# A change to a kernel

A Trainium2 kernel in raw Bass. Each change is traced through the code before it is run; then its result is given, and at the end why.

## The inputs

From the reference program:

~~~python
D_MODEL = 1024
BATCH = 1
SEQ = 1024
DEPTH = 1
DEC_BATCH = 8
DEC_SEQ = 16
PAST_LEN = 256
CHUNK = 64
HEAD_DIM = 64
ATTN_SCALE = HEAD_DIM ** -0.5
NEG_INF = -1e30
EPS = 1e-6
A_HEADS = 8
A_WIDTH = A_HEADS * HEAD_DIM
A_BACK_CHUNKS = 8
A_PAST = A_BACK_CHUNKS * CHUNK
A_BAND = (A_BACK_CHUNKS + 1) * CHUNK
REL_CLIP = 256
REL_SIZE = (CHUNK - 1) + REL_CLIP + 1
B_HEADS = 8
B_KV_HEADS = 2
B_GROUP = B_HEADS // B_KV_HEADS
B_WIDTH = B_HEADS * HEAD_DIM
B_KV_WIDTH = B_KV_HEADS * HEAD_DIM
B_WINDOW = 128
B_BACK_CHUNKS = B_WINDOW // CHUNK
B_PAST = B_BACK_CHUNKS * CHUNK
B_BAND = (B_BACK_CHUNKS + 1) * CHUNK
MIX_WIDTH = A_WIDTH + B_WIDTH
IN_WIDTH = 3 * A_WIDTH + B_WIDTH + 2 * B_KV_WIDTH
PEER_HEADS = 8
N_KEYS = 128
N_EXPERTS = N_KEYS * N_KEYS
PEER_TOPK = 16
D_KEY = 256
D_HALF = D_KEY // 2
PEER_BLOCK = 128
kernel_name = "hymba_chunk_band_swa_peer_stream_step"
_drawn_inputs = setup_inputs
def setup_inputs(seed: int = 0) -> dict:
    key = jax.random.key(seed)
    ks = jax.random.split(key, 20)
    f32 = jnp.float32
    la = min(A_PAST, PAST_LEN)
    lb = min(B_WINDOW, PAST_LEN)
    def nrm(k, shape, scale):
        return jax.random.normal(k, shape, f32) * scale
    return {
        "x_prompt": nrm(ks[0], (BATCH, SEQ, D_MODEL), 1.0),
        "x_sample": nrm(ks[1], (DEC_BATCH, DEC_SEQ, D_MODEL), 1.0),
        "cache_a_k": nrm(ks[2], (DEPTH, DEC_BATCH, la, A_HEADS, HEAD_DIM), 1.0),
        "cache_a_v": nrm(ks[3], (DEPTH, DEC_BATCH, la, A_HEADS, HEAD_DIM), 1.0),
        "cache_b_k": nrm(ks[4], (DEPTH, DEC_BATCH, lb, B_KV_HEADS, HEAD_DIM), 1.0),
        "cache_b_v": nrm(ks[5], (DEPTH, DEC_BATCH, lb, B_KV_HEADS, HEAD_DIM), 1.0),
        "norm1_g": 1.0 + nrm(ks[6], (DEPTH, D_MODEL), 0.02),
        "w_in": nrm(ks[7], (DEPTH, D_MODEL, IN_WIDTH), D_MODEL ** -0.5),
        "rel_bias": nrm(ks[8], (DEPTH, A_HEADS, REL_SIZE), 0.1),
        "sinks": nrm(ks[9], (DEPTH, B_HEADS), 0.5),
        "out_norm_a_g": 1.0 + nrm(ks[10], (DEPTH, A_WIDTH), 0.02),
        "out_norm_b_g": 1.0 + nrm(ks[11], (DEPTH, B_WIDTH), 0.02),
        "w_out": nrm(ks[12], (DEPTH, MIX_WIDTH, D_MODEL), MIX_WIDTH ** -0.5),
        "norm2_g": 1.0 + nrm(ks[13], (DEPTH, D_MODEL), 0.02),
        "w_query": nrm(ks[14], (DEPTH, D_MODEL, PEER_HEADS * D_KEY), D_MODEL ** -0.5),
        "sub_keys": nrm(ks[15], (DEPTH, PEER_HEADS, 2, N_KEYS, D_HALF), D_HALF ** -0.5),
        "expert_u": nrm(ks[16], (DEPTH, N_EXPERTS, D_MODEL), D_MODEL ** -0.5),
        "expert_v": nrm(ks[17], (DEPTH, N_EXPERTS, D_MODEL), PEER_HEADS ** -0.5),
        "norm_f_g": 1.0 + nrm(ks[18], (D_MODEL,), 0.02),
    }
def setup_inputs(seed=0):
    import zlib
    import numpy as np
    out = dict(_drawn_inputs(seed))
    spreads = {}
    factors = {'out_norm_a_g': 9.629, 'out_norm_b_g': 9.61, 'norm2_g': 8.95, 'norm_f_g': 8.414}
    for name, (base, spread) in spreads.items():
        noise = np.random.default_rng([zlib.crc32(name.encode()), seed]).standard_normal(out[name].shape)
        drawn = base * np.exp(spread * noise) if base else spread * noise
        out[name] = __import__('jax').numpy.asarray(drawn.astype(out[name].dtype))
    for name, factor in factors.items():
        out[name] = (out[name] * factor).astype(out[name].dtype)
    return out
~~~

## The kernel

This version passes the check below. Parts that the changes do not touch are left out, as marked.

~~~python
import concourse.bass as bass
from concourse import mybir
from concourse.alu_op_type import AluOpType as ALU
# ... lines 4 to 9 stand in the diff
D = 1024
KD = D // P
HD = 64
H = 8
AW = H * HD
NT_PROMPT = 8
NT = 9
W_IN = 3 * AW + AW + 4 * HD
A_BLK = 5
A_KEYS = A_BLK * P
B_KEYS = 2 * P
# ... lines 21 to 23 left out
CB = 128
EPS = 1e-6
SCALE = HD ** -0.5
NEG = -1e30
LOWEST = -3.0e38
NKEYS = 128
TOPK = 16
ROWS = [TOPK // (i + 1) for i in range(TOPK)]
# ... lines 32 to 53 stand in the diff
TILE_PARTS = item_parts(15)
class Chain:
    def __init__(self, eng, sem):
        self.eng, self.sem, self.n = eng, sem, 0
    def restart(self):
        self.settle()
        self.eng.sem_clear(self.sem)
        self.n = 0
    def mark(self, ins):
        ins.then_inc(self.sem, 1)
        self.n += 1
    def pass_on(self):
        self.eng.sem_inc(self.sem, 1)
        self.n += 1
        self.settle()
    def settle(self):
        self.eng.wait_ge(self.sem, self.n)
# ... lines 71 to 83 left out
def build(nc, ins, outs):
    (x_prompt, x_sample, ckT, cv, ckbT, cvb, g1, w_in, bias_a, bias_b, bias_sa, bias_sb, sinks, sink_rows,
     g_ab, w_out, g2, w_query, subk, experts, gf) = ins
    (y_p, y_s, ak_p, av_p, bk_p, bv_p, ak_s, av_s, bk_s, bv_s) = outs
    h_dram = nc.dram_tensor("h_scratch", (NT * P, D), F32, kind="Internal").ap()
    ctx = ExitStack()
    with ctx:
        def sem(name):
            return ctx.enter_context(nc.semaphore(name))
        PS = ctx.enter_context(nc.psum_tensor("PS", [P, 8, 512], F32))
        ident_t = ctx.enter_context(nc.sbuf_tensor("ident", [P, P], F32))
        ident = ident_t[:, :]
        eps = ctx.enter_context(nc.sbuf_tensor("eps", [P, 1], F32))[:, :]
        arena_t = ctx.enter_context(nc.sbuf_tensor("arena", [P, ARENA], F32))
# ... lines 98 to 100 left out
        def carve(*shape):
            n = 1
            for s in shape:
                n *= s
            v = arena_t[:, top[0]:top[0] + n]
            top[0] += n
            assert top[0] <= ARENA, top[0]
            if len(shape) == 2:
                v = v.rearrange("p (a b) -> p a b", a=shape[0])
            return v
        w_in_sb = carve(KD, W_IN)
        w_query_sb = arena_t[:, 0:KD * 2048].rearrange("p (a b) -> p a b", a=KD)
        subk_sb = arena_t[:, KD * 2048:KD * 2048 + 16 * P].rearrange("p (a b) -> p a b", a=16)
# ... lines 114 to 165 left out
        S_BANK = (0, 1)
        S_OWN = 2
        PT_BANK = (3, 4)
        PT_OWN = 5
        OA_BANK = 6
        OB_BANK = 5
        UNIT = 7
# ... lines 173 to 231 left out
        with nc.Block() as block:
            @block.sync
            def _(sp):
# ... lines 235 to 242 left out
                sp.dma_start(sink_sb[:, 0:H], sinks[0:1, :].broadcast_to([P, H])).then_inc(const_in, 16)
                sp.dma_start(sink_sb[:, H:H + 1], sink_rows).then_inc(const_in, 16)
# ... lines 245 to 249 left out
                def store_h(t, p):
                    sp.wait_ge(h_ready, 2 * t + 2 + CREDIT)
                    sp.dma_start(h_dram[bass.ds(t * P, P), :], x_sb[p]).then_inc(h_stored, 16)
                    sp.wait_ge(h_stored, 16 * t + 16)
                with sp.Fori(0, 2) as i:
                    for p in range(2):
                        sp.sem_inc(z_free, 1)
# ... lines 257 to 259 left out
                for t in range(4, NT_PROMPT):
# ... lines 261 to 263 left out
                    sp.dma_start(ak_p[rows, :], z[:, AW:2 * AW]).then_inc(kv_stored, 16)
                    sp.dma_start(av_p[rows, :], z[:, VA]).then_inc(kv_stored, 16)
# ... lines 266 to 460 left out
            def _(dve):
# ... lines 462 to 548 left out
                def collect(b):
                    fr = bass.ds(b * FR, FR)
                    dve.wait_ge(doT_psum, b + 1)
                    oa = PS[:, 6, :].rearrange("p (j c) -> p j c", j=4)
                    ob = PS[:, 7, 0:P].rearrange("p (n g f) -> p n g f", n=2, g=4)
                    dve.tensor_copy(xT[0:64, 0:4, fr], oa[0:64, :, 0:FR]).then_inc(doT_ready, 1)
                    dve.tensor_copy(xT[64:P, 0:4, fr], oa[64:P, :, FR:2 * FR]).then_inc(doT_ready, 1)
                    dve.tensor_copy(xT[0:64, 4:8, fr], ob[0:64, 0]).then_inc(doT_ready, 1)
                    dve.tensor_copy(xT[64:P, 4:8, fr], ob[64:P, 1]).then_inc(doT_ready, 1)
                def stream(b, p, first=False, last=False):
                    cols = (slice(0, CA + FR), slice(CA + FR, CA + FR + CB + FR))
                    for g, (bias, floor) in enumerate(((bias_sa_sb, LOWEST), (bias_sb_sb, sink_sb[:, H:H + 1]))):
                        dve.wait_ge(ds_psum, 2 * b + g + 1 + CREDIT)
# ... lines 562 to 580 left out
                    for g in range(2):
                        dve.tensor_scalar(sc[p][:, cols[g]], sc[p][:, cols[g]], rcp_s[p][:, g:g + 1], None,
                                          ALU.mult).then_inc(dp_ready, 1)
                    ch.restart()
                dve.wait_ge(qkT_ready, 4 * NT_PROMPT + 4)
# ... lines 586 to 601 left out
            def _(pe):
                def tr(bank, k, src):
                    return pe.transpose(PS[:, bank, k * P:(k + 1) * P], src, ident)
                def piece(t, k):
                    if k < 2:
# ... lines 607 to 610 left out
                        for j in range(4):
                            mm = tr(UNIT, j, xn[:, (4 * k + j) * P:(4 * k + j + 1) * P])
                        mm.then_inc(xT_psum, 1)
# ... lines 614 to 621 left out
                    for j in range(KD):
                        mm = pe.matmul(PS[:, UNIT, 0:w], xT[:, j, :], w_in_sb[:, j, 512 * c:512 * c + w],
                                       start=(j == 0), stop=(j == KD - 1))
                    mm.then_inc(proj_psum, 1)
                def turn_qk(t):
                    pe.wait_ge(z_ready, 5 * t + 4)
                    for bank, z0, n in ((0, 0, 4), (2, 3 * AW, 4), (1, AW, 4), (3, 4 * AW, 1)):
                        for k in range(n):
                            mm = tr(bank, k, z[:, z0 + k * P:z0 + (k + 1) * P])
                        mm.then_inc(qkT_psum, 1)
                def scores(t, n):
# ... lines 633 to 635 left out
                    if n < H:
                        rows = slice(64 * (n % 2), 64 * (n % 2) + 64)
                        mm = pe.matmul(PS[:, S_BANK[q], :], qT[rows, n // 2, :], k_win[rows, n // 2, 0:4 * P],
# ... lines 639 to 641 left out
                        mm = pe.matmul(PS[:, S_OWN, 0:P], qT[rows, n // 2, :], k_win[rows, n // 2, 4 * P:A_KEYS],
                                       start=True, stop=True)
                    else:
                        kv, g = (n - H) // 4, (n - H) % 4
                        rows = slice(64 * kv, 64 * kv + 64)
                        mm = pe.matmul(PS[:, S_BANK[q], 0:B_KEYS], qT[rows, 4 + g, :], kb_win[rows, :],
                                       start=True, stop=True)
                    mm.then_inc(s_psum, 1)
                def turn(t, n):
# ... lines 651 to 654 left out
                    for k in range(A_BLK if n < H else 2):
                        if k == 4 and n:
                            pe.wait_ge(pT_ready, TILE_PARTS * t + item_parts(n - 1) - 1)
                        mm = tr(PT_BANK[q] if k < 4 else PT_OWN, k % 4, sc[q][:, k * P:(k + 1) * P])
                    mm.then_inc(pT_psum, 1)
                def weigh(t, n):
                    pe.wait_ge(pT_ready, TILE_PARTS * t + item_parts(n))
                    if n < H:
                        cols = slice(n * HD, min(n + 2, H) * HD)
                        for k in range(A_BLK):
                            mm = pe.matmul(PS[:, OA_BANK, cols], pT[n % 2][:, k, :],
                                           v_win[:, k, cols], start=(k == 0), stop=(k == A_BLK - 1))
                    else:
                        h = n - H
                        kv = h // 4
                        for k in range(2):
                            mm = pe.matmul(PS[:, OB_BANK, h * HD:(h + 1) * HD], pT[n % 2][:, k, :],
                                           vb_win[:, k, kv * HD:(kv + 1) * HD], start=(k == 0), stop=(k == 1))
                    mm.then_inc(o_psum, 1)
                def out_project(t, next_t):
                    pe.wait_ge(on_ready, 2 * t + 2)
                    for k in range(KD):
                        mm = tr(4 + k // 4, k % 4, o_sb[:, k * P:(k + 1) * P])
                    mm.then_inc(oT_psum, 1)
                    pe.wait_ge(oT_ready, t + 1)
                    for c in range(2):
                        if c:
                            pe.wait_ge(z_ready, 5 * next_t + 5)
                        for k in range(KD):
                            mm = pe.matmul(PS[:, 6 + c, :], oT[:, k, :], w_out_sb[:, k, 512 * c:512 * c + 512],
                                           start=(k == 0), stop=(k == KD - 1))
                        mm.then_inc(wo_psum, 1)
# ... lines 687 to 690 left out
                with pe.Fori(0, NT_PROMPT) as t:
# ... lines 692 to 694 left out
                    pe.wait_ge(shifted, t + 1 + CREDIT)
                    pe.wait_ge(h_ready, 2 * t + CREDIT)
# ... lines 697 to 709 left out
                def stream_scores(b, p, i):
# ... lines 711 to 713 left out
                    for keys, rhs in ((slice(0, CA), lambda j: ckT_sb[p][:, j, :]),
                                      (slice(CA, CA + FR), lambda j: k_win[:, j, new])):
                        for j in range(4):
                            mm = pe.matmul(PS[:, p, keys], qx_sb[p][:, j * P:(j + 1) * P], rhs(j),
                                           start=(j == 0), stop=(j == 3))
                    mm.then_inc(ds_psum, 1)
# ... lines 720 to 722 left out
                def stream_values(b, p, i):
                    pe.wait_ge(cache_v_in[p], 64 * i + 64)
                    pe.wait_ge(dp_ready, 2 * b + 2)
                    pe.wait_ge(dpT_ready, 4 * b + CREDIT)
# ... lines 727 to 732 left out
                    pe.wait_ge(dpT_ready, 4 * b + 4 + CREDIT)
                    pe.wait_ge(doT_ready, 4 * b + CREDIT)
# ... lines 735 to 743 left out
                pe.wait_ge(qkT_ready, 4 * NT_PROMPT + 4)
                stream_scores(0, 0, 0)
                pe.wait_ge(h_ready, 2 * NT_PROMPT + CREDIT)
# ... lines 747 to 751 left out
                stream_scores(7, 1, 3)
                stream_values(6, 0, 3)
                stream_values(7, 1, 3)
                pe.wait_ge(doT_ready, 4 * STREAMS + CREDIT)
                for k in range(KD):
                    mm = tr(k // 4, k % 4, xT[:, k, :])
                mm.then_inc(do_psum, 1)
# ... lines 759 to 776 stand in the diff
        cand = carve(H, CAND)
        expert_of = carve(H, CAND)
        c_left = carve(CAND)
        fv = carve(H, TOPK)
# ... lines 781 to 846 stand in the diff
                sp.dma_start(hb[0], h_dram[0:P, :]).then_inc(h_in[0], 16)
# ... lines 848 to 964 stand in the diff
                    ch.mark(dve.match_replace(left, values[:, 0:8], src, LOWEST))
                    ch.mark(dve.max_index(idx[:, 0:8], values[:, 0:8], src))
                    ch.settle()
# ... lines 968 to 986 stand in the diff
                        si4 = si.rearrange("p (h two) k -> p h two k", two=2)
                        sv4 = sv.rearrange("p (h two) k -> p h two k", two=2)
                        ch.mark(dve.tensor_scalar(si4[:, hs, 0, :], si4[:, hs, 0, :], float(NKEYS), None, ALU.mult))
                        ch.settle()
                        at = 0
                        for i, w in enumerate(ROWS):
                            if w == 1 and i and ROWS[i - 1] == 1:
                                continue
                            m = ROWS.count(1) if w == 1 else 1
                            for dst, v4 in ((cand, sv4), (expert_of, si4)):
# ... lines 997 to 999 left out
                                else:
                                    a = v4[:, hs, 0, i:i + 1].broadcast_to([P, QSP, w])
                                    b = v4[:, hs, 1, 0:w]
                                ch.mark(dve.tensor_tensor(dst[:, hs, at:at + w * m], a, b, ALU.add))
                            at += w * m
                        assert at == CAND
                        ch.settle()
                        for h in range(QSP * k, QSP * (k + 1)):
# ... lines 1008 to 1013 stand in the diff
                        for h in range(QSP):
                            ch.mark(dve.tensor_tensor(
                                oh[:, h], rank.unsqueeze(1).broadcast_to([P, TOPK, CAND]),
                                fi[:, QSP * k + h, :].unsqueeze(2).broadcast_to([P, TOPK, CAND]), ALU.is_equal))
                        ch.settle()
                        for h in range(QSP):
                            ch.mark(dve.tensor_tensor(
# ... lines 1021 to 1103 stand in the diff
    import concourse.bacc as bacc
    from concourse import mybir as mb
    from concourse.bass_utils import run_bass_kernel_spmd as run
    rel = np.asarray(rel_bias)[0]
    dist = 512 + np.arange(128)[:, None] - np.arange(640)[None, :]
    bias_a = rel[:, np.clip(dist, -63, 256) + 63].transpose(1, 0, 2)
    dist_s = 256 + np.arange(16)[:, None] - np.arange(272)[None, :]
    bias_sa = rel[:, np.clip(dist_s, -63, 256) + 63].reshape(128, 272)
# ... lines 1112 to 1144 left out
    for name, a in arrays.items():
        a = np.ascontiguousarray(a)
        sent[f"in_{name}"] = a
        ins.append(nc.dram_tensor(f"in_{name}", a.shape, mb.dt.from_np(a.dtype), kind="ExternalInput").ap())
# ... lines 1149 to 1156 left out
~~~

## The check

Each version is built for the chip and then run in the instruction-level simulator with its race detector on. The run must end, and the outputs must be finite and agree with the reference within bounds. A version can fail by a data race, a semaphore race, a deadlock, NaN or inf, wrong values, a read of memory that it has not written, or a refusal by the build. The simulator fills memory that was never written with NaN and refuses most reads of bytes that still belong to an earlier tile.

## Change 1, to the kernel above

~~~diff
--- before.py
+++ after.py
@@ -4,6 +4,7 @@
 from contextlib import ExitStack
 F32 = mybir.dt.float32
 U32 = mybir.dt.uint32
+BF16 = mybir.dt.bfloat16
 ACT = mybir.ActivationFunctionType
 AX_X = mybir.AxisListType.X
 P = 128
@@ -32,22 +33,26 @@
 CAND = sum(ROWS)
 SLOTS = H * TOPK
 RING = 8
-GROUP = 2
 QSP = 2
-PARTS = 16
-PER_PART = SLOTS // PARTS
-PAIRS = H // QSP
-AHEAD = 4
-ROUTE_AT = {4: [("keys", 0)], 5: [("halves", 0)], 6: [("keys", 1), ("sums", 0)], 7: [("halves", 1)],
-            8: [("keys", 2), ("experts", 0)], 9: [("halves", 2)], 10: [("keys", 3), ("sums", 1)],
-            11: [("halves", 3)], 12: [("experts", 1), ("sums", 2)], 13: [("experts", 2)],
-            14: [("sums", 3)], 15: [("experts", 3), ("gates", 0, PAIRS)]}
-FIRST = [("keys", 0), ("halves", 0), ("keys", 1), ("sums", 0), ("experts", 0), ("gates", 0, 1), ("keys", 2),
-         ("halves", 1), ("sums", 1), ("keys", 3), ("experts", 1), ("gates", 1, 1), 0, ("halves", 2),
-         ("sums", 2), ("experts", 2), ("gates", 2, 1), 1, ("halves", 3), ("sums", 3), ("experts", 3),
-         ("gates", 3, 1), 2, 3]
+FOURS = SLOTS // 4
+COLLECT_AT, SQUARES_AT, FINISH_AT = 1, 2, 3
+PE_ORDER = [("x2T",)] + [s for k in range(4) for s in [("q", k, l) for l in range(4)] + [("keys", k)]] + [("turn",)]
+PE_AT = {5: [("x2T",)], 23: [("turn",)], 14: [("keys", 3)]}
+for k in range(4):
+    PE_AT.setdefault(6 + 2 * k, [])
+    if k:
+        PE_AT[6 + 2 * k] += [("keys", k - 1)]
+    PE_AT[6 + 2 * k] += [("q", k, 0), ("q", k, 1)]
+    PE_AT[7 + 2 * k] = [("q", k, 2), ("q", k, 3)]
+ACT_AT = {4: [("norm",)], 6: [("x2T",)], 8: [("q", 0)], 9: [("keys", 0)], 10: [("q", 1)], 11: [("keys", 1)],
+          12: [("q", 2)], 13: [("keys", 2)], 14: [("q", 3)], 15: [("keys", 3)], 22: [("gates",)], 24: [("turned",)]}
+ACT_ORDER = [s for f in sorted(ACT_AT) for s in ACT_AT[f]]
+DVE_AT = {4: [("norm",)], 6: [("split",)], 9: [("halves", 0)], 10: [("sums", 0)], 11: [("halves", 1)],
+          12: [("experts", 0)], 13: [("halves", 2)], 14: [("sums", 1)], 15: [("halves", 3)], 16: [("experts", 1)],
+          17: [("sums", 2)], 18: [("experts", 2)], 19: [("sums", 3)], 20: [("experts", 3)], 21: [("shift",)],
+          22: [("gates",)], 24: [("turned",)]}
+DVE_ORDER = [s for f in sorted(DVE_AT) for s in DVE_AT[f]]
 ARENA = 53000
-Y_CREDIT = 2
 CREDIT = 1
 def item_parts(n):
     return 2 * (n + 1) if n < H else 2 * H + n - H + 1
@@ -759,18 +764,20 @@
                 out_project(NT_PROMPT, NT_PROMPT)
         top[0] = shared_top
         uv = [carve(2 * D) for _ in range(RING)]
-        x2 = [carve(D) for _ in range(2)]
+        x3 = [carve(2 * D).bitcast(BF16).rearrange("p (g c) -> p g c", g=4) for _ in range(2)]
+        x2 = carve(D)
         hb = [carve(D) for _ in range(2)]
         x2T = carve(KD, P)
         qT2 = carve(2 * QSP, P)
-        s_sb = carve(16, P)
+        s_sb = carve(8, P)
         s_left = carve(P)
         g2_bc = carve(D)
         gf_bc = carve(D)
         y_sb = carve(D)
-        diag = carve(RING, P)
         rank = carve(CAND)
-        onehot = carve(QSP * TOPK, CAND)
+        onehot_w = carve(QSP * TOPK * CAND)
+        onehot = onehot_w.rearrange("p (a b) -> p a b", b=CAND)
+        parts3 = [onehot_w[:, 512 * c:512 * c + 512].bitcast(BF16) for c in range(3)]
         sv = carve(16, TOPK)
         si_u = carve(16, TOPK).bitcast(U32)
         si = carve(16, TOPK)
@@ -781,66 +788,58 @@
         fi_u = carve(H, TOPK).bitcast(U32)
         fi = carve(H, TOPK)
         eidx = carve(SLOTS)
-        expert_idx = [carve(SLOTS).bitcast(U32) for _ in range(2)]
-        gate = [carve(SLOTS) for _ in range(2)]
+        gate = carve(SLOTS)
+        expert_T = [carve(SLOTS).bitcast(U32) for _ in range(2)]
+        gate_T = [carve(SLOTS) for _ in range(2)]
         gden = carve(H)
-        a_dot = [carve(GROUP) for _ in range(2)]
-        a_gelu = [carve(GROUP) for _ in range(2)]
-        wgt = [carve(GROUP) for _ in range(2)]
+        a_dot = [carve(4) for _ in range(2)]
+        a_gelu = [carve(4) for _ in range(2)]
+        wz = [carve(4, 63) for _ in range(2)]
+        pick = carve(16).bitcast(BF16)
         ss2 = carve(2)
         rstd2 = carve(2)
         newton2 = carve(2, 1)
+        ACC, Q_BANK, K_BANK = 0, 6, 7
         bc_in = sem("bc_in")
         h_in = [sem(f"h_in{p}") for p in range(2)]
         rank_ready = sem("rank_ready")
+        zeros_ready = sem("zeros_ready")
+        pick_ready = sem("pick_ready")
         chain_b = sem("chain_b")
-        gather_chain = sem("gather_chain")
+        pool_b = sem("pool_b")
         ss2_ready = sem("ss2_ready")
         rms2_ready = sem("rms2_ready")
         x2_ready = sem("x2_ready")
+        split_ready = sem("split_ready")
+        x3_in = [sem(f"x3_in{p}") for p in range(2)]
         x2T_psum = sem("x2T_psum")
         x2T_ready = sem("x2T_ready")
         q_psum = sem("q_psum")
         q_ready = sem("q_ready")
         key_psum = sem("key_psum")
         key_ready = sem("key_ready")
+        halves_done = sem("halves_done")
         g_shift = sem("g_shift")
         g_exp = sem("g_exp")
+        eidx_ready = sem("eidx_ready")
+        gate_ready = sem("gate_ready")
+        turn_psum = sem("turn_psum")
+        gate_T_ready = sem("gate_T_ready")
         routed = sem("routed")
         uv_in = [sem(f"uv_in{s}") for s in range(RING)]
+        xb_ready = sem("xb_ready")
         dots_ready = sem("dots_ready")
         gelu_ready = sem("gelu_ready")
         wgt_ready = sem("wgt_ready")
-        diag_ready = sem("diag_ready")
-        slot_used = sem("slot_used")
+        four_used = sem("four_used")
+        acc_free = sem("acc_free")
         ssf_ready = sem("ssf_ready")
         rmsf_ready = sem("rmsf_ready")
-        opened = sem("opened")
         y_ready = sem("y_ready")
         y_stored = sem("y_stored")
-        def pieces(run, route_part, finish):
-            def tiles(t, u, p, more):
-                for part in range(AHEAD, PARTS):
-                    if more:
-                        for step, *pairs in ROUTE_AT[part]:
-                            route_part(t + 1, u + p, 1 - p, step, *pairs)
-                    run(t, p, part)
-                if more:
-                    run(t + 1, 1 - p, 0)
-                finish(t, p)
-                if more:
-                    for part in range(1, AHEAD):
-                        run(t + 1, 1 - p, part)
-            def first():
-                for item in FIRST:
-                    if isinstance(item, int):
-                        run(0, 0, item)
-                    else:
-                        step, *pairs = item
-                        route_part(0, 0, 0, step, *pairs)
-            return first, tiles
-        def gate_turn(t, k):
-            return k + 1 if isinstance(t, int) and t == 0 else t + PAIRS
+        def xb(n):
+            b = 2 + 2 * (n % 2)
+            return PS[:, b:b + 2, :].rearrange("p a b -> p (a b)")
         with nc.Block() as block:
             @block.sync
             def _(sp):
@@ -848,117 +847,128 @@
                 sp.dma_start(g2_bc, g2[0:1, :].broadcast_to([P, D])).then_inc(bc_in, 16)
                 sp.dma_start(gf_bc, gf[0:1, :].broadcast_to([P, D])).then_inc(bc_in, 16)
                 sp.dma_start(hb[1], h_dram[P:2 * P, :]).then_inc(h_in[1], 16)
-                def load_h(t, p):
-                    sp.wait_ge(opened, t - 1)
-                    sp.dma_start(hb[p], h_dram[bass.ds(t * P, P), :]).then_inc(h_in[p], 16)
-                def store(t, dst):
-                    sp.wait_ge(y_ready, t + 1 + Y_CREDIT)
-                    sp.dma_start(dst, y_sb).then_inc(y_stored, 16)
-                with sp.Fori(0, 3) as i:
-                    for p in range(2):
-                        t = 2 * i + p
-                        load_h(t + 2, p)
-                        store(t, y_p[bass.ds(t * P, P), :])
-                load_h(NT_PROMPT, 0)
-                store(6, y_p[6 * P:7 * P, :])
-                store(7, y_p[7 * P:8 * P, :])
-                store(NT_PROMPT, y_s)
-                sp.wait_ge(y_stored, 16 * NT + 16 * CREDIT)
+                def spread(t):
+                    sp.wait_ge(split_ready, 3 * t + 3)
+                    if t >= 2:
+                        sp.wait_ge(xb_ready, SLOTS * (t - 1))
+                    for c in range(3):
+                        for g in range(4):
+                            sp.dma_start(x3[t % 2][32 * c:32 * c + 32, g, :], parts3[c][32 * g:32 * g + 32, :])\
+                              .then_inc(x3_in[t % 2], 16)
+                def store(t):
+                    sp.wait_ge(y_ready, t + 1)
+                    sp.dma_start(y_p[t * P:(t + 1) * P, :] if t < NT_PROMPT else y_s, y_sb).then_inc(y_stored, 16)
+                spread(0)
+                for t in range(NT):
+                    if t >= 1:
+                        if t + 1 < NT:
+                            sp.wait_ge(ssf_ready, t)
+                            sp.dma_start(hb[(t + 1) % 2], h_dram[(t + 1) * P:(t + 2) * P, :])\
+                              .then_inc(h_in[(t + 1) % 2], 16)
+                        store(t - 1)
+                    if t + 1 < NT:
+                        spread(t + 1)
+                store(NT - 1)
+                sp.wait_ge(y_stored, 16 * NT)
             @block.gpsimd
             def _(pool):
-                pool.sem_inc(y_stored, 16 * CREDIT)
-                pool.sem_inc(y_ready, Y_CREDIT)
+                ch = Chain(pool, pool_b)
                 pool.iota(rank, pattern=[[1, CAND]], base=0, channel_multiplier=0,
                           allow_small_or_imprecise_dtypes=True).then_inc(rank_ready, 1)
-                ch = Chain(pool, gather_chain)
-                def gathers(t, p):
-                    for s in range(SLOTS):
-                        r = s % RING
-                        if s % (QSP * TOPK) == 0:
-                            pool.wait_ge(routed, PAIRS * t + s // (QSP * TOPK) + 1)
-                            ch.pass_on()
-                        if s >= RING or not isinstance(t, int) or t > 0:
-                            pool.wait_ge(slot_used, t * SLOTS + s - RING + 1)
-                            ch.pass_on()
+                pool.wait_ge(rank_ready, 1)
+                ch.mark(pool.memset(pick, 0.0))
+                ch.settle()
+                for i, z in enumerate(wz):
+                    pool.memset(z, 0.0).then_inc(zeros_ready, 1)
+                    pool.wait_ge(zeros_ready, i + 1)
+                for c in range(3):
+                    if c:
+                        pool.wait_ge(pick_ready, c)
+                    rows = slice(32 * c, 32 * c + 32)
+                    pool.affine_select(out=pick[rows, :], in_=pick[rows, :], compare_op=ALU.not_equal, fill=1.0,
+                                       base=0, pattern=[[-1, 32]], channel_multiplier=1).then_inc(pick_ready, 1)
+                pool.wait_ge(pick_ready, 3)
+                for t in range(NT):
+                    pool.wait_ge(routed, t + 1)
+                    for o in range(SLOTS):
+                        n = t * SLOTS + o
+                        tok = 32 * (o % 4) + o // 4
+                        r = n % RING
+                        if n >= RING and (n - RING) % 4 == 0:
+                            pool.wait_ge(four_used, (n - RING) // 4 + 1)
                         pool.indirect_dma_start(
                             out=uv[r], out_offset=None, in_=experts,
-                            in_offset=bass.IndirectOffsetOnAxis(ap=expert_idx[p][:, s:s + 1], axis=0))\
+                            in_offset=bass.IndirectOffsetOnAxis(ap=expert_T[t % 2][:, tok:tok + 1], axis=0))\
                             .then_inc(uv_in[r], 16)
-                    ch.restart()
-                gathers(0, 0)
-                gathers(1, 1)
-                with pool.Fori(1, 4) as i:
-                    for p in range(2):
-                        gathers(2 * i + p, p)
-                gathers(NT_PROMPT, 0)
             @block.scalar
             def _(act):
-                def run(t, p, part):
-                    for g in range(PER_PART // GROUP):
-                        n = part * (PER_PART // GROUP) + g
-                        q = n % 2
-                        grp = t * (SLOTS // GROUP) + n
-                        act.wait_ge(dots_ready, grp * GROUP + GROUP)
-                        act.activation(a_gelu[q], a_dot[q], ACT.Gelu).then_inc(gelu_ready, 1)
-                        act.wait_ge(wgt_ready, grp + 1)
-                        for k in range(GROUP):
-                            s = n * GROUP + k
-                            if s >= RING or not isinstance(t, int) or t > 0:
-                                act.wait_ge(slot_used, t * SLOTS + s - RING + 1)
-                            act.activation(diag[:, s % RING, :], ident, ACT.Copy,
-                                           scale=wgt[q][:, k:k + 1]).then_inc(diag_ready, 1)
-                def route_part(t, u, p, step, k, n=1):
-                    if step == "keys" and k == 0:
-                        act.wait_ge(h_in[p], 16 * u + 16)
-                        act.activation(x2[p], hb[p], ACT.Square, accum_out=ss2[:, 0:1]).then_inc(ss2_ready, 1)
+                def route(t, step, k=0):
+                    p = t % 2
+                    if step == "norm":
+                        act.wait_ge(h_in[p], 16 * (t // 2) + 16)
+                        act.activation(x2, hb[p], ACT.Square, accum_out=ss2[:, 0:1]).then_inc(ss2_ready, 1)
                         act.wait_ge(ss2_ready, t + 1)
                         act.activation(rstd2[:, 0:1], ss2[:, 0:1], ACT.Sqrt, bias=eps, scale=1.0 / D)\
                            .then_inc(rms2_ready, 1)
+                    if step == "x2T":
                         act.wait_ge(x2T_psum, t + 1)
-                        act.copy(x2T.rearrange("p a b -> p (a b)"), PS[:, 4:6, :].rearrange("p a b -> p (a b)"))\
-                           .then_inc(x2T_ready, 1)
+                        act.copy(x2T.rearrange("p a b -> p (a b)"),
+                                 PS[:, Q_BANK:K_BANK + 1, :].rearrange("p a b -> p (a b)")).then_inc(x2T_ready, 1)
+                    if step == "q":
+                        act.wait_ge(q_psum, 4 * t + k + 1)
+                        act.copy(qT2.rearrange("p a b -> p (a b)"), PS[:, Q_BANK, :]).then_inc(q_ready, 1)
                     if step == "keys":
-                        act.wait_ge(q_psum, 4 * t + k + 1)
-                        act.copy(qT2.rearrange("p a b -> p (a b)"), PS[:, 6, :]).then_inc(q_ready, 1)
                         act.wait_ge(key_psum, 4 * t + k + 1)
-                        act.copy(s_sb[:, 4 * k:4 * k + 4, :].rearrange("p a b -> p (a b)"), PS[:, 7, :])\
+                        if 4 * t + k >= 2:
+                            act.wait_ge(halves_done, 4 * t + k - 1)
+                        at = 4 * (k % 2)
+                        act.copy(s_sb[:, at:at + 4, :].rearrange("p a b -> p (a b)"), PS[:, K_BANK, :])\
                            .then_inc(key_ready, 1)
                     if step == "gates":
-                        act.wait_ge(g_shift, gate_turn(t, k))
-                        g = gate[p][:, QSP * TOPK * k:QSP * TOPK * (k + n)]
-                        act.activation(g, g, ACT.Exp).then_inc(g_exp, 1)
-                def finish(t, p):
-                    act.wait_ge(slot_used, (t + 1) * SLOTS)
-                    act.wait_ge(y_stored, 16 * t + 16 * CREDIT)
-                    act.activation(y_sb, PS[:, 2 * p:2 * p + 2, :].rearrange("p a b -> p (a b)"), ACT.Square,
-                                   accum_out=ss2[:, 1:2]).then_inc(ssf_ready, 1)
+                        act.wait_ge(g_shift, t + 1)
+                        act.activation(gate, gate, ACT.Exp).then_inc(g_exp, 1)
+                    if step == "turned":
+                        act.wait_ge(turn_psum, 2 * t + 2)
+                        act.copy(gate_T[p], PS[:, K_BANK, 0:P]).then_inc(gate_T_ready, 1)
+                def squares(t):
+                    act.wait_ge(acc_free, t + 1)
+                    act.activation(hb[t % 2], y_sb, ACT.Square, accum_out=ss2[:, 1:2]).then_inc(ssf_ready, 1)
                     act.wait_ge(ssf_ready, t + 1)
                     act.activation(rstd2[:, 1:2], ss2[:, 1:2], ACT.Sqrt, bias=eps, scale=1.0 / D)\
                        .then_inc(rmsf_ready, 1)
-                first, tiles = pieces(run, route_part, finish)
-                first()
-                with act.Fori(0, 4) as i:
-                    for p in range(2):
-                        tiles(2 * i + p, i, p, True)
-                tiles(NT_PROMPT, NT_PROMPT // 2, 0, False)
+                for step, *k in ACT_ORDER:
+                    route(0, step, *k)
+                for t in range(NT):
+                    for f in range(FOURS):
+                        if t + 1 < NT:
+                            for step, *k in ACT_AT.get(f, ()):
+                                route(t + 1, step, *k)
+                        if t and f == SQUARES_AT:
+                            squares(t - 1)
+                        n = t * FOURS + f
+                        act.wait_ge(dots_ready, 4 * n + 4)
+                        act.activation(a_gelu[n % 2], a_dot[n % 2], ACT.Gelu).then_inc(gelu_ready, 1)
+                squares(NT - 1)
             @block.vector
             def _(dve):
                 ch = Chain(dve, chain_b)
-                def run(t, p, part):
-                    for g in range(PER_PART // GROUP):
-                        n = part * (PER_PART // GROUP) + g
-                        q = n % 2
-                        for k in range(GROUP):
-                            s = n * GROUP + k
-                            r = s % RING
-                            dve.wait_ge(uv_in[r], 16 * (t * (SLOTS // RING) + s // RING + 1))
-                            dve.tensor_tensor_reduce(uv[r][:, 0:D], uv[r][:, 0:D], x2[p], 1.0, 0.0, ALU.mult,
-                                                     ALU.add, a_dot[q][:, k:k + 1])\
-                               .then_inc(dots_ready, 1)
-                        grp = t * (SLOTS // GROUP) + n
-                        dve.wait_ge(gelu_ready, grp + 1)
-                        dve.tensor_tensor(wgt[q], a_gelu[q], gate[p][:, n * GROUP:(n + 1) * GROUP], ALU.mult)\
-                           .then_inc(wgt_ready, 1)
+                def dot(t, o):
+                    n = t * SLOTS + o
+                    r = n % RING
+                    dve.wait_ge(xb_ready, n + 1)
+                    dve.wait_ge(uv_in[r], 16 * (n // RING + 1))
+                    dve.tensor_tensor_reduce(uv[r][:, 0:D], uv[r][:, 0:D], xb(n), 1.0, 0.0, ALU.mult, ALU.add,
+                                             a_dot[(n // 4) % 2][:, n % 4:n % 4 + 1]).then_inc(dots_ready, 1)
+                def weight(n):
+                    t, f = n // FOURS, n % FOURS
+                    dve.wait_ge(gelu_ready, n + 1)
+                    if n >= 2:
+                        dve.wait_ge(four_used, n - 1)
+                    if f == 0:
+                        dve.wait_ge(gate_T_ready, t + 1)
+                    dve.tensor_tensor(wz[n % 2][:, :, 31], a_gelu[n % 2],
+                                      gate_T[t % 2].rearrange("p (g j) -> p g j", g=4)[:, :, f], ALU.mult)\
+                       .then_inc(wgt_ready, 1)
                 def top16(values, left, src, idx):
                     ch.mark(dve.max(values[:, 0:8], src))
                     ch.settle()
@@ -968,19 +978,34 @@
                     ch.mark(dve.max(values[:, 8:16], left))
                     ch.settle()
                     ch.mark(dve.max_index(idx[:, 8:16], values[:, 8:16], left))
-                def route_part(t, u, p, step, k, n=1):
-                    hs = slice(QSP * k, QSP * (k + n))
-                    if step == "keys" and k == 0:
+                def route(t, step, k=0):
+                    p = t % 2
+                    hs = slice(QSP * k, QSP * (k + 1))
+                    if step == "norm":
                         dve.wait_ge(rms2_ready, t + 1)
                         invert_rms(dve, ch, rstd2[:, 0:1], ss2[:, 0:1], newton2, D)
-                        dve.scalar_tensor_tensor(out=x2[p], in0=hb[p], scalar=rstd2[:, 0:1], in1=g2_bc,
+                        dve.scalar_tensor_tensor(out=x2, in0=hb[p], scalar=rstd2[:, 0:1], in1=g2_bc,
                                                  op0=ALU.mult, op1=ALU.mult).then_inc(x2_ready, 1)
+                    if step == "split":
+                        left = y_sb
+                        dve.wait_ge(x2_ready, t + 1)
+                        dve.tensor_copy(parts3[0], x2).then_inc(split_ready, 1)
+                        dve.wait_ge(split_ready, 3 * t + 1)
+                        if t >= 2:
+                            dve.wait_ge(y_stored, 16 * (t - 1))
+                        ch.mark(dve.tensor_tensor(left, x2, parts3[0], ALU.subtract))
+                        ch.settle()
+                        dve.tensor_copy(parts3[1], left).then_inc(split_ready, 1)
+                        dve.wait_ge(split_ready, 3 * t + 2)
+                        dve.tensor_tensor(parts3[2], left, parts3[1], ALU.subtract).then_inc(split_ready, 1)
                     if step == "halves":
                         dve.wait_ge(key_ready, 4 * t + k + 1)
                         ch.pass_on()
-                        for l in range(4 * k, 4 * k + 4):
-                            top16(sv[:, l, :], s_left, s_sb[:, l, :], si_u[:, l, :])
-                        ch.settle()
+                        for j in range(4):
+                            l = 4 * k + j
+                            top16(sv[:, l, :], s_left, s_sb[:, 4 * (k % 2) + j, :], si_u[:, l, :])
+                        ch.settle()
+                        dve.sem_inc(halves_done, 1)
                     if step == "sums":
                         ch.mark(dve.tensor_copy(si[:, 4 * k:4 * k + 4, :], si_u[:, 4 * k:4 * k + 4, :]))
                         ch.settle()
@@ -1008,6 +1033,8 @@
                             top16(fv[:, h, :], c_left, cand[:, h, :], fi_u[:, h, :])
                         ch.settle()
                     if step == "experts":
+                        if k == 0:
+                            dve.wait_ge(x3_in[p], 16 * 12 * (t // 2 + 1))
                         ch.mark(dve.tensor_copy(fi[:, hs, :], fi_u[:, hs, :]))
                         ch.settle()
                         oh = onehot.rearrange("p (h k) c -> p h k c", h=QSP)
@@ -1021,83 +1048,146 @@
                                 oh[:, h], oh[:, h],
                                 expert_of[:, QSP * k + h, :].unsqueeze(1).broadcast_to([P, TOPK, CAND]), ALU.mult))
                         ch.settle()
-                        ks = slice(QSP * TOPK * k, QSP * TOPK * (k + 1))
-                        ch.mark(dve.tensor_reduce(eidx[:, ks], onehot, AX_X, ALU.add))
-                        ch.settle()
-                        dve.tensor_copy(expert_idx[p][:, ks], eidx[:, ks]).then_inc(routed, 1)
+                        dve.tensor_reduce(eidx[:, QSP * TOPK * k:QSP * TOPK * (k + 1)], onehot, AX_X, ALU.add)\
+                           .then_inc(eidx_ready, 1)
+                    if step == "shift":
+                        dve.tensor_tensor(gate.rearrange("p (h k) -> p h k", h=H), fv,
+                                          fv[:, :, 0:1].broadcast_to([P, H, TOPK]), ALU.subtract).then_inc(g_shift, 1)
                     if step == "gates":
-                        g3 = gate[p].rearrange("p (h k) -> p h k", h=H)[:, hs, :]
-                        d = gden[:, hs]
-                        dve.tensor_tensor(g3, fv[:, hs, :], fv[:, hs, 0:1].broadcast_to([P, QSP * n, TOPK]),
-                                          ALU.subtract).then_inc(g_shift, 1)
-                        dve.wait_ge(g_exp, gate_turn(t, k))
-                        ch.mark(dve.tensor_reduce(d, g3, AX_X, ALU.add))
-                        ch.settle()
-                        ch.mark(dve.reciprocal(d, d))
-                        ch.settle()
-                        ch.mark(dve.tensor_tensor(g3, g3, d.unsqueeze(2).broadcast_to([P, QSP * n, TOPK]), ALU.mult))
+                        g3 = gate.rearrange("p (h k) -> p h k", h=H)
+                        dve.wait_ge(g_exp, t + 1)
+                        ch.mark(dve.tensor_reduce(gden, g3, AX_X, ALU.add))
+                        ch.settle()
+                        ch.mark(dve.reciprocal(gden, gden))
+                        ch.settle()
+                        dve.tensor_tensor(g3, g3, gden.unsqueeze(2).broadcast_to([P, H, TOPK]), ALU.mult)\
+                           .then_inc(gate_ready, 1)
                         ch.restart()
-                def finish(t, p):
+                    if step == "turned":
+                        dve.wait_ge(turn_psum, 2 * t + 1)
+                        dve.tensor_copy(expert_T[p], PS[:, Q_BANK, 0:P]).then_inc(routed, 1)
+                def collect(t):
+                    dve.wait_ge(four_used, FOURS * (t + 1))
+                    if t:
+                        dve.wait_ge(y_stored, 16 * t)
+                    dve.tensor_tensor(y_sb, PS[:, ACC:ACC + 2, :].rearrange("p a b -> p (a b)"), hb[t % 2], ALU.add)\
+                       .then_inc(acc_free, 1)
+                def finish(t):
                     dve.wait_ge(rmsf_ready, t + 1)
                     invert_rms(dve, ch, rstd2[:, 1:2], ss2[:, 1:2], newton2, D)
                     ch.restart()
-                    dve.scalar_tensor_tensor(out=y_sb, in0=PS[:, 2 * p:2 * p + 2, :].rearrange("p a b -> p (a b)"),
-                                             scalar=rstd2[:, 1:2], in1=gf_bc, op0=ALU.mult, op1=ALU.mult)\
-                       .then_inc(y_ready, 1)
+                    dve.scalar_tensor_tensor(out=y_sb, in0=y_sb, scalar=rstd2[:, 1:2], in1=gf_bc,
+                                             op0=ALU.mult, op1=ALU.mult).then_inc(y_ready, 1)
                 dve.wait_ge(bc_in, 32)
                 dve.wait_ge(rank_ready, 1)
-                first, tiles = pieces(run, route_part, finish)
-                first()
-                with dve.Fori(0, 4) as i:
-                    for p in range(2):
-                        tiles(2 * i + p, i, p, True)
-                tiles(NT_PROMPT, NT_PROMPT // 2, 0, False)
+                dve.wait_ge(zeros_ready, 2)
+                for step, *k in DVE_ORDER:
+                    route(0, step, *k)
+                for t in range(NT):
+                    for f in range(FOURS):
+                        n = t * FOURS + f
+                        dot(t, 4 * f)
+                        if t and f == COLLECT_AT:
+                            collect(t - 1)
+                        if n:
+                            weight(n - 1)
+                        for o in range(4 * f + 1, 4 * f + 4):
+                            dot(t, o)
+                        if t and f == FINISH_AT:
+                            finish(t - 1)
+                        if t + 1 < NT:
+                            for step, *k in DVE_AT.get(f, ()):
+                                route(t + 1, step, *k)
+                weight(NT * FOURS - 1)
+                collect(NT - 1)
+                finish(NT - 1)
             @block.tensor
             def _(pe):
-                def run(t, p, part):
-                    if part == 0:
-                        pe.wait_ge(y_ready, t - 1 + Y_CREDIT)
-                        for c in range(2):
-                            mm = pe.matmul(PS[:, 2 * p + c, :], ident, hb[p][:, 512 * c:512 * c + 512],
-                                           start=True, stop=False)
-                        mm.then_inc(opened, 1)
-                    for s in range(part * PER_PART, (part + 1) * PER_PART):
-                        r = s % RING
-                        pe.wait_ge(diag_ready, t * SLOTS + s + 1)
-                        for c in range(2):
-                            mm = pe.matmul(PS[:, 2 * p + c, :], diag[:, r, :],
-                                           uv[r][:, D + 512 * c:D + 512 * c + 512], start=False,
-                                           stop=(s == SLOTS - 1))
-                        mm.then_inc(slot_used, 1)
-                def route_part(t, u, p, step, k, n=1):
-                    if step == "keys" and k == 0:
+                def spread_x(n):
+                    t, o = n // SLOTS, n % SLOTS
+                    if t >= NT:
+                        return
+                    if o == 0:
+                        pe.wait_ge(x3_in[t % 2], 16 * 12 * (t // 2 + 1))
+                    if n >= 2:
+                        pe.wait_ge(dots_ready, n - 1)
+                    g, j = o % 4, o // 4
+                    for c in range(2):
+                        mm = pe.matmul(PS[:, 2 + 2 * (n % 2) + c, :], pick[0:96, j:j + 1].broadcast_to([96, P]),
+                                       x3[t % 2][0:96, g, 512 * c:512 * c + 512], start=True, stop=True)
+                    mm.then_inc(xb_ready, 1)
+                def weigh(n, c):
+                    t, f = n // FOURS, n % FOURS
+                    if c == 0:
+                        pe.wait_ge(wgt_ready, n + 1)
+                        if f == 0 and t:
+                            pe.wait_ge(acc_free, t)
+                    for g in range(4):
+                        r = (4 * n + g) % RING
+                        mm = pe.matmul(PS[32 * g:32 * g + 32, ACC + c, :], wz[n % 2][:, g, 31 - f:63 - f],
+                                       uv[r][:, D + 512 * c:D + 512 * c + 512], start=(f == 0), stop=(f == FOURS - 1))
+                    if c == 1:
+                        mm.then_inc(four_used, 1)
+                def route(t, step, k=0, l=0):
+                    if step == "x2T":
                         pe.wait_ge(x2_ready, t + 1)
+                        if t:
+                            pe.wait_ge(routed, t)
+                            pe.wait_ge(gate_T_ready, t)
                         for j in range(KD):
-                            mm = pe.transpose(PS[:, 4 + j // 4, (j % 4) * P:(j % 4 + 1) * P],
-                                              x2[p][:, j * P:(j + 1) * P], ident)
+                            mm = pe.transpose(PS[:, Q_BANK + j // 4, (j % 4) * P:(j % 4 + 1) * P],
+                                              x2[:, j * P:(j + 1) * P], ident)
                         mm.then_inc(x2T_psum, 1)
-                        pe.wait_ge(x2T_ready, t + 1)
+                    if step == "q":
+                        if l == 0 and k == 0:
+                            pe.wait_ge(x2T_ready, t + 1)
+                        if l == 0 and k:
+                            pe.wait_ge(q_ready, 4 * t + k)
+                        c = (4 * k + l) * P
+                        for j in range(KD):
+                            mm = pe.matmul(PS[:, Q_BANK, l * P:(l + 1) * P], w_query_sb[:, j, c:c + P], x2T[:, j, :],
+                                           start=(j == 0), stop=(j == KD - 1))
+                        if l == 3:
+                            mm.then_inc(q_psum, 1)
                     if step == "keys":
+                        pe.wait_ge(q_ready, 4 * t + k + 1)
+                        if k:
+                            pe.wait_ge(key_ready, 4 * t + k)
                         for l in range(4):
-                            c = (4 * k + l) * P
-                            for j in range(KD):
-                                mm = pe.matmul(PS[:, 6, l * P:(l + 1) * P], w_query_sb[:, j, c:c + P], x2T[:, j, :],
-                                               start=(j == 0), stop=(j == KD - 1))
-                        mm.then_inc(q_psum, 1)
-                        pe.wait_ge(q_ready, 4 * t + k + 1)
-                        for l in range(4):
-                            mm = pe.matmul(PS[:, 7, l * P:(l + 1) * P], qT2[:, l, :], subk_sb[:, 4 * k + l, :],
+                            mm = pe.matmul(PS[:, K_BANK, l * P:(l + 1) * P], qT2[:, l, :], subk_sb[:, 4 * k + l, :],
                                            start=True, stop=True)
                         mm.then_inc(key_psum, 1)
-                def finish(t, p):
-                    pass
+                    if step == "turn":
+                        pe.wait_ge(eidx_ready, 4 * t + 4)
+                        pe.transpose(PS[:, Q_BANK, 0:P], eidx, ident).then_inc(turn_psum, 1)
+                        pe.wait_ge(gate_ready, t + 1)
+                        pe.transpose(PS[:, K_BANK, 0:P], gate, ident).then_inc(turn_psum, 1)
                 pe.wait_ge(w_query_ready, 16 * (KD + 1))
-                first, tiles = pieces(run, route_part, finish)
-                first()
-                with pe.Fori(0, 4) as i:
-                    for p in range(2):
-                        tiles(2 * i + p, i, p, True)
-                tiles(NT_PROMPT, NT_PROMPT // 2, 0, False)
+                for step, *k in PE_ORDER:
+                    route(0, step, *k)
+                pe.wait_ge(pick_ready, 3)
+                spread_x(0)
+                spread_x(1)
+                for t in range(NT):
+                    for f in range(FOURS):
+                        n = t * FOURS + f
+                        steps = PE_AT.get(f, ()) if t + 1 < NT else ()
+                        spread_x(4 * n + 2)
+                        if n:
+                            weigh(n - 1, 0)
+                        spread_x(4 * n + 3)
+                        if n:
+                            weigh(n - 1, 1)
+                        for step, *k in steps[:1]:
+                            route(t + 1, step, *k)
+                        spread_x(4 * n + 4)
+                        for step, *k in steps[1:2]:
+                            route(t + 1, step, *k)
+                        spread_x(4 * n + 5)
+                        for step, *k in steps[2:]:
+                            route(t + 1, step, *k)
+                weigh(NT * FOURS - 1, 0)
+                weigh(NT * FOURS - 1, 1)
 def kernel(x_prompt, x_sample, cache_a_k, cache_a_v, cache_b_k, cache_b_v, norm1_g, w_in, rel_bias, sinks,
            out_norm_a_g, out_norm_b_g, w_out, norm2_g, w_query, sub_keys, expert_u, expert_v, norm_f_g):
     import numpy as np
~~~

### Trace

1. The diff in order.
 - Constants: `BF16`, `FOURS = 32`, static schedules `PE_AT`, `ACT_AT`, `DVE_AT`.
 - Buffers: `x3`, one `x2`, `s_sb` of 8, `onehot_w` aliased by `parts3`, `expert_T`, `gate_T`, `wz`, `pick`. `diag` goes.
 - Banks: accumulator 0-1, broadcast x in 2-5, routing in 6-7.
 - Sync: `spread`, `hb` loads, stores.
 - Pool: zero fills, three `affine_select`, per-token gathers.
 - ACT: routing, gelu, `squares`.
 - DVE: `dot`, `weight`, `split`, `collect`, `finish`.
 - PE: `spread_x`, `weigh`, `turn`. All loops become static.

2. Does the arena hold? In words, the changes are x3 +4096, x2 -1024, s_sb -1024, diag -1024, gate -128, gate_T +256, a_dot and a_gelu +8, wz against wgt +500, pick +16: net +1676. If `shared_top` is 16384+2048 = 18432, the old sum is about 51038 and the new one about 52714, or 210856 bytes of 212000. The line setting `shared_top` is left out, but this fits. `parts3` needs 1536 words of 32*50 = 1600.

3. Is the arithmetic the same? `eidx` [token, slot] is transposed to [slot, token]; indices below 16384 are exact in fp32. Gather o takes `tok = 32 * (o % 4) + o // 4`: o=0 gives token 0, o=5 token 33, o=127 token 127. `spread_x` uses g=o%4, j=o//4. `x3` row 32c+j, group g, holds part c of token 32g+j, and `pick` rows j, 32+j and 64+j hold the 1.0 of column j, so the product sums the three bf16 parts of that token on all 128 partitions. Three parts carry nearly all of fp32.

4. Does `weigh` hit the right row? The weight sits in column 31 of 63; window `31 - f:63 - f` puts it at column f, so f=0 and f=31 both stay inside the window. Output partition 32g+f is the same token, and `gate_T` viewed at [g, f] agrees. `start=(f == 0)` clears bank × quadrant; by the Trainium skill's PSUM page other quadrants are independent, and the four g use different quadrants. Nothing else starts a group in banks 0-1. The residual formerly entered through ident; `collect` adds `hb[t % 2]` instead.

5. Are new operands legal? DVE's `dot` has one PSUM input and one SBUF input. The stationary operand is a bf16 step-0 broadcast with K=96 and N=512 in one bank. Column tiles start at 0/32/64/96. Pool touches SBUF only, and the x3 DMAs keep one dtype. `expert_T` is an fp32-to-uint32 copy, as with the old index copy.

6. Who writes before first read? `pick` is zeroed, then filled with `pick_ready` at 3; PE waits for 3. Both `wz` are fully zeroed, and DVE waits `zeros_ready` 2. Whether `affine_select` counts channels from the slice start for rows 32 and 64 is what the three-slice loop with base=0 relies on; no printed line contradicts it.

7. Steady ring. `spread_x(n)` waits `dots_ready` n-1, so xb(n-2) has been read: n=2 waits 1, n=1151 waits 1150. Gather n=8 waits `four_used` 1, and n=1148 waits 286, freeing four 285 (elements 1140-1143). `four_used` implies the weight, the gelu and hence the dots of that four, so both halves of `uv[r]` are free. `weight(n)` waits `four_used` n-1, meaning four n-2 is finished with the same `wz`. `a_gelu` is rewritten by gelu(F) after dots 4F+4; dot 4F+3 needs xb 4F+3, which PE issues after waiting for wgt F, so weight(F-2) is past.

8. Can that cycle stop? In iteration F, DVE does dot 4F (xb issued in F-1), then weight(F-1), whose gelu needs only earlier dots. PE's spread 4F+2 needs that one dot. PE's `weigh(F-1, 0)` then needs wgt F. Spread 4F+3 needs dot 4F+1, whose xb came in F-1. No cycle here.

9. Tile boundary, t=1. At n=32 PE runs weigh(31). At f=1 DVE does dot, then `collect(0)` on `four_used` 32, giving `acc_free` 1, then weight(32). PE's weigh(32) waits for acc_free 1, which precedes that weight. ACT squares at f=2, before gelu 34; DVE finishes at f=3. Sync loads `hb[0]` on ssf_ready 1, and ACT's norm for tile 2 comes at f=4. All edges point backward.

10. `y_sb` doubles as split scratch. For T=2, split waits y_stored 16, i.e. store(0), which sync issues before spread(2). Its last reader precedes the x3 DMA, for which DVE waits in experts 0, well before collect. `hb` junk written by squares(t) comes after collect's read, and the reload follows ssf_ready.

11. `parts3` under `onehot`: `wait_ge(x3_in[p], 16 * 12 * (t // 2 + 1))` in experts 0 waits 192 for tiles 0-1 and 960 for tile 8, the full twelve DMAs. Does x3 get overwritten early? spread(2) waits xb_ready 128, all of tile 0. The eidx reduce is no longer settled before the next experts writes onehot; is that a race? Between them lie other chained DVE ops that are settled, and the vector queue is strict FIFO with each pipe drained, so the old read has ended.

12. Routing banks. x2T writes 6-7 after routed T and gate_T_ready T. q0 waits x2T_ready; q k waits q_ready 4T+k. keys k waits key_ready 4T+k. `s_sb` half k%2 is refilled only after halves_done 4T+k-1: k=2 needs 4T+1. `turn` writes bank 6 after eidx_ready, then bank 7; DVE reads 6, ACT reads 7, so the readers do not share a bank. `gate` is rewritten at shift after DVE waited key_ready, which ACT gives only after PE's key_psum, produced later than the gate transpose.

13. Do the routing schedules deadlock? PE f=8 keys0 needs ACT q0 at its f=8, which needs q_psum from PE f=7 and gelu 7, whose dots use xb 31 from PE f=7. PE f=23 turn needs DVE f=22 gates, which needs ACT exp at f=22. ACT f=24 follows PE f=23. The prologue orders agree: ACT keys2 waits for halves 0, which DVE has already ordered after keys0.

14. `expert_T[p]` and `gate_T[p]` for T are rewritten in tile T-1 at f=24; their users in T-2 ended by the start of T-1. DMA counters per slot have one DMA in flight; the twelve on `x3_in` are waited for in full.

15. No fault follows. The riskiest access is `parts3` aliased on `onehot_w`, closed by the `x3_in` wait in experts 0. Residual doubt rests on the unseen `shared_top` and on channel counting in `affine_select`. The forecast is a pass.

Verdict before the run: it passes the check (chance of passing: 82 in 100).

### Result

The version passed the check. It also gave the right result on a Trainium2 chip.

## Why change 1 passed

A near version failed with a data race:

~~~text
RaceCondition: Serialization hazard (Pool instruction with Q7 core 2 writing SBUF partitions 32-47 then Pool instruction with Q7 core 0 writing SBUF partitions 32-47): the earlier instruction is Pool instruction #177 and engine Pool is only synchronized with Pool instructions through #175 when the current instruction issues; two Q7 cores both reading, or both writing, the same 16 SBUF partitions at the same time can corrupt data and hang the Pool engine (seen on trn2 hardware). Make the Pool engine wait for the earlier instruction's completion before it issues the current one.
Earlier instruction:
[cut]
~~~

From that version to this one:

~~~diff
--- before.py
+++ after.py
@@ -876,12 +876,17 @@
                 pool.iota(rank, pattern=[[1, CAND]], base=0, channel_multiplier=0,
                           allow_small_or_imprecise_dtypes=True).then_inc(rank_ready, 1)
+                pool.wait_ge(rank_ready, 1)
                 ch.mark(pool.memset(pick, 0.0))
-                for z in wz:
+                ch.settle()
+                for i, z in enumerate(wz):
                     pool.memset(z, 0.0).then_inc(zeros_ready, 1)
-                ch.settle()
+                    pool.wait_ge(zeros_ready, i + 1)
                 for c in range(3):
+                    if c:
+                        pool.wait_ge(pick_ready, c)
                     rows = slice(32 * c, 32 * c + 32)
                     pool.affine_select(out=pick[rows, :], in_=pick[rows, :], compare_op=ALU.not_equal, fill=1.0,
                                        base=0, pattern=[[-1, 32]], channel_multiplier=1).then_inc(pick_ready, 1)
+                pool.wait_ge(pick_ready, 3)
                 for t in range(NT):
                     pool.wait_ge(routed, t + 1)
~~~

The easiest place to break is the Pool setup. The settled rule is that a Pool compute instruction counts its Q7 cores from its operand's start partition. The full-height memsets of `pick` and `wz` start at partition 0, so core 2 writes partitions 32-47. The `affine_select` on `rows = slice(32 * c, 32 * c + 32)` with c=1 starts at 32, so core 0 writes those same partitions. The message names the hazard: two cores both reading, or both writing, the same 16 partitions at once can corrupt data and hang the engine. It names partitions, not tensors; here the `wz` memset and the select on `pick` write different buffers.

The near version's `ch.settle()` waited only for the marked `pick` memset, because the `wz` memsets incremented `zeros_ready`, on which Pool never waited. Message instruction #177 is likely the second `wz` memset, with #175 the `pick` memset; the message does not name the buffers. Here `pool.wait_ge(zeros_ready, i + 1)` follows each `wz` memset, so both are finished before any select.

The selects also change start partition among themselves: core 0 serves 0-15, then 32-47, then 64-79. `pool.wait_ge(pick_ready, c)` orders them, and `pool.wait_ge(pick_ready, 3)` closes the last before the gathers. The near run shows only the #177 pair; what omitting each other added wait would do is not run.

The trace in hindsight. The forecast was right, but the trace never tested the risk that the near version exposed. Step 6 checked that PE and DVE wait for `pick` and `wz`, and raised the channel counting; it did not compare Q7 cores between neighbouring Pool instructions, and step 5 stopped at "Pool touches SBUF only".

Step 15 is false in "The riskiest access is `parts3`": the demonstrated fault was the `wz` memset against the `affine_select`, closed by `zeros_ready`.

Step 11's "so the old read has ended" leans on the drain, which the Trainium skill's VectorE page calls no data-visibility fence.

The arena sum in step 2 rested on the left-out `shared_top`. The pass settles that the arena fits, and makes it likely that `affine_select` counts channels from the slice start, since wrong ones would spoil `pick`. Step 14 is slightly off in "ended by the start of T-1": the last `weight` of tile T-2 runs at f=0 of tile T-1 and still reads `gate_T`, though well before the rewrite at f=24. The printed counts in the other steps recompute correctly.

To carry over. When a change adds Pool compute instructions whose operands start at different partitions, map each one's Q7 cores from its start partition and look for a Pool wait or an explicit drain that covers the earlier instruction, even where the tensors differ.
